# A change to a kernel

A Trainium2 kernel in raw Bass. Each change is traced through the code before it is run; then its result is given, and at the end why.

## The inputs

From the reference program:

~~~python
D_MODEL = 1024
BATCH = 1
SEQ = 256
DEPTH = 1
DEC_BATCH = 8
DEC_SEQ = 1
PAST_LEN = 2048
PAGE_SIZE = 128
D_MIX = D_MODEL
D_ATTN = D_MIX // 2
D_CONV = D_MIX - D_ATTN
HEAD_DIM = 64
N_HEADS = D_ATTN // HEAD_DIM
CONV_W = 3
MOBA_BLOCK = 256
MOBA_TOPK = 3
D_FF = 2816
FFN_CONV_W = 3
Q_CHUNK = 16
LN_EPS = 1e-5
DEEPNORM_ALPHA = (2.0 * DEPTH) ** 0.25
DEEPNORM_BETA = (8.0 * DEPTH) ** -0.25
D_IN_PROJ = 3 * D_ATTN + 3 * D_CONV
SPLITS = (D_ATTN, 2 * D_ATTN, 3 * D_ATTN, 3 * D_ATTN + D_CONV, 3 * D_ATTN + 2 * D_CONV)
kernel_name = "hymba_moba_shortconv_convffn_deepnorm_step"
_drawn_inputs = setup_inputs
def setup_inputs(seed: int = 0) -> dict:
    key = jax.random.key(seed)
    ks = jax.random.split(key, 20)
    n_pages = PAST_LEN // PAGE_SIZE
    n_phys = (DEC_BATCH * n_pages * 5) // 4
    f32 = jnp.float32
    x_prompt = jax.random.normal(ks[0], (BATCH, SEQ, D_MODEL), f32)
    x_sample = jax.random.normal(ks[1], (DEC_BATCH, DEC_SEQ, D_MODEL), f32)
    cache_k = jax.random.normal(ks[2], (DEPTH, n_phys, PAGE_SIZE, N_HEADS, HEAD_DIM), f32)
    cache_v = jax.random.normal(ks[3], (DEPTH, n_phys, PAGE_SIZE, N_HEADS, HEAD_DIM), f32) * DEEPNORM_BETA
    state_conv = jax.random.normal(ks[4], (DEPTH, DEC_BATCH, CONV_W - 1, D_CONV), f32)
    state_ffn_conv = jax.random.normal(ks[5], (DEPTH, DEC_BATCH, FFN_CONV_W - 1, 2 * D_FF), f32) * DEEPNORM_BETA
    page_table = jax.random.permutation(ks[6], n_phys)[:DEC_BATCH * n_pages].reshape(DEC_BATCH, n_pages).astype(jnp.int32)
    col_scale = jnp.concatenate([jnp.ones((2 * D_ATTN,), f32), jnp.full((D_ATTN,), DEEPNORM_BETA, f32),
                                 jnp.ones((3 * D_CONV,), f32)])
    w_in = jax.random.normal(ks[7], (DEPTH, D_MODEL, D_IN_PROJ), f32) * D_MODEL ** -0.5 * col_scale
    w_conv = jax.random.normal(ks[8], (DEPTH, CONV_W, D_CONV), f32) * CONV_W ** -0.5
    w_out = jax.random.normal(ks[9], (DEPTH, D_MIX, D_MODEL), f32) * D_MIX ** -0.5 * DEEPNORM_BETA
    ln1_g = 1.0 + 0.02 * jax.random.normal(ks[10], (DEPTH, D_MODEL), f32)
    ln1_b = 0.02 * jax.random.normal(ks[11], (DEPTH, D_MODEL), f32)
    w_ffn_up = jax.random.normal(ks[12], (DEPTH, D_MODEL, 2 * D_FF), f32) * D_MODEL ** -0.5 * DEEPNORM_BETA
    w_ffn_conv = jax.random.normal(ks[13], (DEPTH, FFN_CONV_W, 2 * D_FF), f32) * FFN_CONV_W ** -0.5
    w_ffn_down = jax.random.normal(ks[14], (DEPTH, D_FF, D_MODEL), f32) * D_FF ** -0.5 * DEEPNORM_BETA
    ln2_g = 1.0 + 0.02 * jax.random.normal(ks[15], (DEPTH, D_MODEL), f32)
    ln2_b = 0.02 * jax.random.normal(ks[16], (DEPTH, D_MODEL), f32)
    return {"x_prompt": x_prompt, "x_sample": x_sample, "cache_k": cache_k, "cache_v": cache_v,
            "state_conv": state_conv, "state_ffn_conv": state_ffn_conv, "page_table": page_table,
            "w_in": w_in, "w_conv": w_conv, "w_out": w_out, "ln1_g": ln1_g, "ln1_b": ln1_b,
            "w_ffn_up": w_ffn_up, "w_ffn_conv": w_ffn_conv, "w_ffn_down": w_ffn_down,
            "ln2_g": ln2_g, "ln2_b": ln2_b}
def setup_inputs(seed=0):
    import zlib
    import numpy as np
    out = dict(_drawn_inputs(seed))
    spreads = {}
    factors = {'ln1_g': 7.962, 'ln1_b': 7.743, 'ln2_g': 8.131, 'ln2_b': 8.153}
    for name, (base, spread) in spreads.items():
        noise = np.random.default_rng([zlib.crc32(name.encode()), seed]).standard_normal(out[name].shape)
        drawn = base * np.exp(spread * noise) if base else spread * noise
        out[name] = __import__('jax').numpy.asarray(drawn.astype(out[name].dtype))
    for name, factor in factors.items():
        out[name] = (out[name] * factor).astype(out[name].dtype)
    return out
~~~

## The kernel

This version passes the check below. Parts that the changes do not touch are left out, as marked.

~~~python
from contextlib import ExitStack
import numpy as np
import concourse.bass as bass
from concourse import mybir
ALU = mybir.AluOpType
ACT = mybir.ActivationFunctionType
AX = mybir.AxisListType
F32 = mybir.dt.float32
I32 = mybir.dt.int32
P = 128
D = 1024
KT = D // P
NPR = 256
NS = 8
R = NPR + NS
NH, DH = 8, 64
DA = NH * DH
NPAGE, PAGE = 16, 128
NBLK = 8
TOPK = 3
PAST = NPAGE * PAGE
FF = 2816
FT = FF // P
ALPHA = 2.0 ** 0.25
EPS = 1e-5
ZW = 2 + NPR + 3 * NS
UW = ZW - 2
TAIL = NPR - 2
NTAIL = R - TAIL
GP = 4
SLOTS = NPAGE // GP
FAR = 1.0e30
BIG = -1.0e30
STATE_ROWS = 2 * NS
STACK = STATE_ROWS + 3
def build(nc, x_prompt, x_sample, cache_k, cache_v, state_conv, state_ffn_conv, page_table,
          w_in, w_conv, w_out, ln1_g, ln1_b, w_ffn_up, w_ffn_conv, w_ffn_down, ln2_g, ln2_b,
          c_ident, c_dist, c_bias, c_slope, c_diag, c_head, c_tie, c_sel,
          y_prompt, y_sample, k_prompt, v_prompt, conv_prompt, ffn_conv_prompt,
          k_sample, v_sample, conv_sample, ffn_conv_sample):
    n_phys = cache_k.shape[1]
    pages_k = cache_k.rearrange("l n t h d -> (l n) t (h d)")
    pages_v = cache_v.rearrange("l n t h d -> (l n) t (h d)")
    win = w_in[0].rearrange("(k p) n -> p k n", p=P)
    wout = w_out[0].rearrange("(k p) n -> p k n", p=P)
    wup = w_ffn_up[0].rearrange("(k p) n -> p k n", p=P)
    wdown = w_ffn_down[0].rearrange("(k p) n -> p k n", p=P)
    ctx = ExitStack()
    with ctx:
        def sb(name, shape, dt=F32):
            return ctx.enter_context(nc.sbuf_tensor(name, shape, dt))[:]
        def sem(name):
            return ctx.enter_context(nc.semaphore(name))
        ident = sb("ident", [P, P])
        ones = sb("ones", [P, P])
        dist = sb("dist", [P, 3 * P])
        alibi = sb("alibi", [P, NPAGE, NH])
        slope = sb("slope", [P, NH])
        diag = sb("diag", [P, DA])
        headmask = sb("headmask", [P, 2])
        tie = sb("tie", [P, NBLK, NBLK], I32)
# ... lines 62 to 70 left out
        KV = sb("KV", [P, SLOTS * GP * DA])
        zbuf = sb("zbuf", [P, 24 * R])
        qk = sb("qk", [P, 2, NS * DA])
        T = sb("T", [P, NS, NPAGE + 1, NH])
# ... lines 75 to 85 left out
        ownT = sb("ownT", [P, 4 * NS, 2])
        Pw = sb("Pw", [P, 2, NPAGE + 1, 32])
        OM = sb("OM", [P, 2, DA])
# ... lines 89 to 106 left out
        prod = qk[:, 1, :].rearrange("p (u n) -> p u n", u=2)
# ... lines 108 to 111 left out
        Z = KV[:, 2 * FT * P:2 * FT * P + 4 * ZW].rearrange("p (s n) -> p s n", s=4)
        U = KV[:, 2 * FT * P + 4 * ZW:2 * FT * P + 8 * ZW].rearrange("p (s n) -> p s n", s=4)
# ... lines 114 to 121 left out
        ps = ctx.enter_context(nc.psum_tensor("ps", [P, 8, 512], F32))[:]
# ... lines 123 to 127 left out
        s_const = sem("const_landed")
        s_x = sem("x_landed")
        s_stack = sem("stack_landed")
        s_pt = sem("pages_landed")
        s_win = [sem(f"win_landed{i}") for i in range(2)]
        s_kv = [sem(f"kv_landed{i}") for i in range(SLOTS)]
        s_ones = sem("ones_set")
        s_zero = sem("padding_zeroed")
        s_xps = sem("x_transposed")
        s_xc = sem("x_copied")
        s_stps = sem("stack_transposed")
        s_std = sem("stack_copied")
        s_lnps, s_lnT = sem("ln_transposed"), sem("ln_copied")
        s_z = sem("z_product")
        s_ze = sem("z_copied")
        s_qsps, s_qs = sem("q_rows_ps"), sem("q_rows")
        s_qbps, s_qb = sem("q_broadcast_ps"), sem("q_broadcast")
        s_kused, s_vused = sem("k_slot_used"), sem("v_slot_used")
        s_red = sem("scores_summed")
        s_dve = sem("dve_chain")
        s_pool = sem("pool_chain")
        s_own, s_ownps, s_ownT = sem("own_products"), sem("own_ps"), sem("own_scores")
        s_gps = sem("gate_sums_ps")
        s_pm, s_pmps = sem("token_max"), sem("token_max_ps")
        s_dg, s_mps = sem("max_diag"), sem("max_broadcast_ps")
        s_sh, s_ex = sem("scores_shifted"), sem("probs_ready")
        s_sm, s_dps = sem("prob_sums"), sem("denominators_ps")
        s_soft = sem("denominators_inverted")
        s_rowps, s_rowcp = sem("kv_rows_ps"), sem("kv_rows_copied")
        s_ch, s_cvT = sem("mixer_gated"), sem("mixer_done")
        s_ctps, s_ctail = sem("mixer_tail_ps"), sem("mixer_tail")
        s_pw = sem("p_normalised")
        s_om = sem("pv_masked")
        s_ot, s_otc = sem("sample_out_ps"), sem("sample_out_copied")
        s_stg = sem("heads_staged")
        s_sc, s_scm = sem("head_scores"), sem("head_scores_masked")
        s_hm, s_nm, s_he = sem("head_raw_max"), sem("head_max"), sem("head_exp")
# ... lines 165 to 186 left out
        def states(t, n):
            return t[:, n, 0:STATE_ROWS].rearrange("p (b k) -> p b k", k=2)
        def tap(t, n, k):
            return t[:, n, STATE_ROWS + k:STATE_ROWS + k + 1]
        def new_cols(z):
            return z[:, NPR + 4:ZW:3]
        block = ctx.enter_context(nc.Block())
        @block.sync
        def _(sp):
# ... lines 196 to 200 left out
            def load(pages, b, s):
                _, ids = nc.values_load_multi_w_load_instructions(
                    pt[0:1, bass.ds(b * NPAGE + GP * s, GP)], engines=[mybir.EngineType.SP],
                    min_val=0, max_val=n_phys - 1)
                for g in range(GP):
                    sp.dma_start(kv[:, s, g, :],
                                 pages[bass.ds(ids[g], 1)].rearrange("o t d -> (o t) d")).then_inc(s_kv[s], 16)
            load(pages_k, 0, 0)
            sp.dma_start(rows, x_prompt[0].rearrange("(r p) d -> p r d", p=P)).then_inc(s_x, 16)
# ... lines 210 to 217 left out
            for dst, src in ((dist, c_dist), (alibi, c_bias), (slope, c_slope), (diag, c_diag),
                             (headmask, c_head), (tie, c_tie),
                             (lnr[0:8, :], ln1_g.rearrange("o (k p) -> (o k) p", p=P)),
                             (lnr[8:16, :], ln1_b.rearrange("o (k p) -> (o k) p", p=P))):
                sp.dma_start(dst, src).then_inc(s_const, 16)
            sp.dma_start(ffn_conv_sample[0, :, 0, :], state_ffn_conv[0, :, 1, :]).then_inc(s_out, 16)
            sp.dma_start(conv_sample[0, :, 0, :], state_conv[0, :, 1, :]).then_inc(s_out, 16)
            with sp.Fori(1, NS) as b:
                for s in range(SLOTS):
                    sp.wait_ge(s_kused, b * SLOTS + (s + 1 - SLOTS))
                    load(pages_k, b, s)
            for s in range(SLOTS):
                sp.wait_ge(s_kused, (NS - 1) * SLOTS + s + 1)
                load(pages_v, 0, s)
            with sp.Fori(1, NS) as b:
                for s in range(SLOTS):
                    sp.wait_ge(s_vused, b * SLOTS + (s + 1 - SLOTS))
                    load(pages_v, b, s)
            sp.wait_ge(s_rowcp, 6)
            kvr = rows.rearrange("p r (w d) -> p r w d", w=2)
            for w, (dst, dsts) in enumerate(((k_prompt, k_sample), (v_prompt, v_sample))):
                sp.dma_start(dst[0, 0].rearrange("(r p) h d -> p r (h d)", p=P), kvr[:, :, w, :]).then_inc(s_kvo, 16)
                sp.dma_start(dsts[0].rearrange("b t h d -> (b t) (h d)"),
                             srows[0:NS, w * DA:(w + 1) * DA]).then_inc(s_kvo, 16)
            sp.wait_ge(s_pw, 1)
            sp.dma_start(g2, ln2_g[0].partition_broadcast(P)).then_inc(s_g2, 16)
# ... lines 244 to 247 left out
            def load_up(u, s):
                half = w2[s][:, 0:KT * 2 * P].rearrange("p (k a n) -> p k a n", k=KT, a=2)
                for a in range(2):
                    sp.dma_start(half[:, :, a, :], wup[:, :, bass.ds(u * P + a * FF, P)]).then_inc(s_wu[s], 16)
            sp.wait_ge(s_vused, NS * SLOTS)
            for s in range(2):
                load_up(s, s)
# ... lines 255 to 261 left out
            with sp.Fori(1, KT // 2) as j:
                for s in range(2):
                    sp.wait_ge(s_dn, 2 * j + (s - 1))
                    sp.dma_start(w2[s].rearrange("p (k n) -> p k n", k=FT),
                                 wdown[:, :, bass.ds(j * 2 * P + s * P, P)]).then_inc(s_wd[s], 16)
            sp.wait_ge(s_ut, 11)
            sp.dma_start(ffn_conv_prompt[0, 0], uprows[0:2, :]).then_inc(s_out, 16)
# ... lines 269 to 278 left out
        def _(pool):
            steps = 0
            def chain(ins):
                nonlocal steps
                steps += 1
                ins.then_inc(s_pool, 1)
                pool.wait_ge(s_pool, steps)
            nc.gpsimd.memset(xsP, 0.0).then_inc(s_pad, 1)
            nc.gpsimd.memset(ones, 1.0).then_inc(s_ones, 1)
            nc.gpsimd.memset(nhalf, -0.5).then_inc(s_zero, 1)
            nc.gpsimd.memset(Pw, 0.0).then_inc(s_zero, 1)
# ... lines 290 to 310 left out
            with pool.Fori(0, 4) as t:
                nc.gpsimd.tensor_copy(stage[:, 0, :], zT[:, bass.ds(t, 1), 0:NPR].rearrange("p o n -> p (o n)")).then_inc(s_stg, 1)
                nc.gpsimd.tensor_copy(stage[:, 1, :], zT[:, bass.ds(t + 4, 1), 0:NPR].rearrange("p o n -> p (o n)")).then_inc(s_stg, 1)
                nc.gpsimd.tensor_copy(vstage, kvr[:, :, 1, bass.ds(t * P, P)]).then_inc(s_stg, 1)
                pool.wait_ge(s_ho, 2 * t + 2)
            pool.wait_ge(s_vused, NS * SLOTS)
            nc.gpsimd.memset(Z[:, :, 0:2], 0.0).then_inc(s_zs, 1)
            def deviations(first):
                for r in range(3):
                    n = P if r < 2 else NS
                    pool.wait_ge(s_var, first + r + 1)
                    chain(nc.gpsimd.tensor_scalar(mv[0:n, r, 1:2], mv[0:n, r, 1:2], EPS, None, ALU.add))
                    nc.gpsimd.tensor_tensor(rstd[0:n, r:r + 1], mv[0:n, r, 1:2], nhalf[0:n, :], ALU.pow).then_inc(s_rstd, 1)
            deviations(0)
            with pool.Fori(0, FT // 2) as j:
                for q in range(4):
                    pool.wait_ge(s_cv, 4 * j + (q + 1))
                    src = stT[:, bass.ds(2 * j + (q // 2 + q % 2 * FT), 1), 0:STATE_ROWS].rearrange("p o (b k) -> p (o b) k", k=2)
                    dst = Z[:, q, 2 + NPR:ZW].rearrange("p (b k) -> p b k", k=3)[:, :, 0:2]
                    nc.gpsimd.tensor_copy(dst, src).then_inc(s_zs, 1)
            deviations(3)
        @block.scalar
        def _(act):
            def load_win(c):
                act.dma_start(wring[:, c % 2, :].rearrange("p (k n) -> p k n", k=KT),
                              win[:, :, c * 512:(c + 1) * 512]).then_inc(s_win[c % 2], 16)
            load_win(0)
            for b in range(NS):
                if b == 2:
                    load_win(1)
                act.wait_ge(s_qbps, b + 1)
                nc.scalar.activation(qb[:, b, :], ps[:, 4 + b % 2, :], ACT.Copy).then_inc(s_qb, 1)
            act.wait_ge(s_stps, 1)
            nc.scalar.activation(stT[:, 0:24, :].rearrange("p n r -> p (n r)"), ps[:, 0, 0:24 * STACK], ACT.Copy).then_inc(s_std, 1)
            act.wait_ge(s_stps, 2)
            nc.scalar.activation(stT[:, 24:48, :].rearrange("p n r -> p (n r)"), ps[:, 1, 0:24 * STACK], ACT.Copy).then_inc(s_std, 1)
            for k in range(KT):
                act.wait_ge(s_xps, k + 1)
                nc.scalar.activation(xT[:, k, :], ps[:, (2 + k) % 4, 0:R], ACT.Copy).then_inc(s_xc, 1)
            def z_tile(n):
                act.wait_ge(s_z, n + 1)
                nc.scalar.activation(zT[:, n, :], ps[:, n % 4, 0:R], ACT.Copy).then_inc(s_ze, 1)
            for n in range(4):
                z_tile(n)
            for c in range(1, 6):
                if c + 1 < 6:
                    act.wait_ge(s_z, 4 * c)
                    load_win(c + 1)
                for n in range(4 * c, 4 * c + 4):
                    z_tile(n)
            act.wait_ge(s_z, 24)
            act.dma_start(wr_out, wout).then_inc(s_wo, 16)
            kvr = rows.rearrange("p r (w d) -> p r w d", w=2)
            for n in range(6):
                act.wait_ge(s_rowps, n + 1)
                if n < 4:
                    nc.scalar.activation(kvr[:, n // 2, n % 2, :], ps[:, n % 4, :], ACT.Copy).then_inc(s_rowcp, 1)
                else:
                    nc.scalar.activation(srows[0:NS, (n - 4) * DA:(n - 3) * DA], ps[0:NS, n % 4, :], ACT.Copy).then_inc(s_rowcp, 1)
            act.wait_ge(s_ownps, 1)
            own = T[:, :, NPAGE, :].rearrange("p b (t s) -> p t b s", s=2)
            for t in range(4):
                nc.scalar.activation(own[:, t], ps[:, 4, 16 * t:16 * t + 16].rearrange("p (b s) -> p b s", s=2),
                                     ACT.Copy).then_inc(s_ownT, 1)
            def exponentials(x):
                act.wait_ge(s_sh, x + 1)
                nc.scalar.activation(T[:, 4 * x:4 * x + 4], T[:, 4 * x:4 * x + 4], ACT.Exp, scale=0.125).then_inc(s_ex, 1)
            exponentials(0)
            act.wait_ge(s_ctps, 1)
            nc.scalar.activation(ctail, ps[0:NTAIL, 2, :], ACT.Copy).then_inc(s_ctail, 1)
            exponentials(1)
            act.sem_inc(s_otc, 1)
            with act.Fori(0, 4) as i:
                for s in range(2):
                    act.wait_ge(s_nm, 2 * i + s + 1)
                    for r, (a, b) in enumerate(((0, P), (P, 3 * P))):
                        nc.scalar.activation(hs[:, s, a:b], hs[:, s, a:b], ACT.Exp, bias=hst[:, s, 1, r:r + 1], scale=0.125,
                                             accum_out=hst[:, s, 2, r:r + 1]).then_inc(s_he, 1)
                for s in range(2):
                    act.wait_ge(s_htp, 2 * i + s + 1)
                    nc.scalar.activation(hT[:, s, :], ps[:, 1 + s, 0:3 * P], ACT.Copy).then_inc(s_ht, 1)
                act.wait_ge(s_ho, 2 * i + 2)
                nc.scalar.activation(catT[:, bass.ds(i, 1), 0:NPR].rearrange("p o n -> p (o n)"),
                                     ps[:, 3, 0:NPR], ACT.Copy).then_inc(s_hoc, 1)
                act.wait_ge(s_ot, i + 2)
                nc.scalar.activation(catT[:, 0:4, bass.ds(2 * i + NPR, 2)],
                                     ps[:, 0, 0:8].rearrange("p (t s) -> p t s", s=2), ACT.Copy).then_inc(s_otc, 1)
            for m in range(KT):
                act.wait_ge(s_b1, m + 1)
                nc.scalar.activation(x1T[:, m, :], ps[:, m % 4, 0:R], ACT.Identity, bias=lnT[:, 8 + m:9 + m],
                                     scale=lnT[:, m:m + 1]).then_inc(s_x1, 1)
            act.sem_inc(s_uz, 4)
            with act.Fori(0, FT // 2) as j:
                for s in range(2):
                    for a in range(2):
                        q = 2 * s + a
                        act.wait_ge(s_cv, 4 * j + (q + 1))
                        act.wait_ge(s_u, 4 * j + (q + 1))
                        bank = ps[:, q, :]
                        nc.scalar.activation(Z[:, q, 2:2 + NPR], bank[:, 0:NPR], ACT.Copy)
                        nc.scalar.activation(new_cols(Z[:, q, :]), bank[:, NPR:R], ACT.Copy)
                        nc.scalar.activation(uptail[:, bass.ds(2 * j + (s + a * FT), 1), :].rearrange("p o n -> p (o n)"),
                                             bank[:, TAIL:R], ACT.Copy).then_inc(s_uz, 1)
                    act.wait_ge(s_cv, 4 * j + (2 * s + 2 + 4))
                    nc.scalar.activation(U[:, 2 * s, 0:UW], U[:, 2 * s, 0:UW], ACT.Silu).then_inc(s_si, 1)
            for c in range(11):
                act.wait_ge(s_utps, c + 1)
                nc.scalar.activation(uprows[:, 512 * c:512 * c + 512], ps[0:NTAIL, 4 + c % 4, :], ACT.Copy).then_inc(s_ut, 1)
        @block.vector
        def _(dve):
            steps = 0
            def chain(ins):
                nonlocal steps
                steps += 1
                ins.then_inc(s_dve, 1)
                dve.wait_ge(s_dve, steps)
            dve.wait_ge(s_pad, 1)
            dve.wait_ge(s_xsps, 1)
            nc.vector.tensor_copy(xsP[:, :, 0:NS], ps[:, 6, 0:KT * NS].rearrange("p (k b) -> p k b", k=KT)).then_inc(s_xsP, 1)
            dve.wait_ge(s_qsps, 1)
            nc.vector.tensor_copy(qs, ps[:, 7, :]).then_inc(s_qs, 1)
            q4 = qb.rearrange("p b (o d) -> p b o d", o=1)
            def token_scores(first, end):
                with dve.Fori(first, end) as b:
                    dve.wait_ge(s_qb, b + 1)
                    q = q4[:, bass.ds(b, 1)].rearrange("p b o d -> p (b o) d").to_broadcast([P, GP, DA])
                    for s0 in (0, 2):
                        for s in (s0, s0 + 1):
                            dve.wait_ge(s_kv[s], 16 * GP * b + 16 * GP)
                            dve.wait_ge(s_red, SLOTS * b + (s + 1))
                            nc.vector.tensor_tensor(prod[:, s % 2, :].rearrange("p (g d) -> p g d", g=GP), kv[:, s], q,
                                                    ALU.mult).then_inc(s_kused, 1)
                        for s in (s0, s0 + 1):
                            dve.wait_ge(s_kused, SLOTS * b + (s + 1))
                            dst = T[:, bass.ds(b, 1), GP * s:GP * s + GP, :].rearrange("p o g h -> p (o g h)")
                            nc.vector.tensor_reduce(dst, prod[:, s % 2, :].rearrange("p (m d) -> p m d", d=DH), AX.X, ALU.add)\
                                .then_inc(s_red, 1)
            def softmax(x):
                Th = T[:, 4 * x:4 * x + 4]
                dve.wait_ge(s_gps, x + 1)
                for b in range(4):
                    src = ps[:, 4, P * b:P * b + P].rearrange("p (k two h) -> p k h two", two=2, h=NH)
                    last = nc.vector.tensor_reduce(gate[:, :, b, :], src, AX.X, ALU.add)
                chain(last)
                gflat = gate.rearrange("p k b h -> p k (b h)")
                gi = gflat.rearrange("p k (m o) -> p k m o", o=1).to_broadcast([P, NBLK, 32, NBLK])
                gj = gate.rearrange("p k b h -> p (b h) k").rearrange("p (o m) k -> p o m k", o=1)\
                    .to_broadcast([P, NBLK, 32, NBLK])
                nc.vector.tensor_tensor(cgt, gj, gi, ALU.is_gt)
                chain(nc.vector.tensor_tensor(cge, gj, gi, ALU.is_ge))
                tb = tie.rearrange("p i (o j) -> p i o j", o=1).to_broadcast([P, NBLK, 32, NBLK])
                chain(nc.vector.copy_predicated(cgt, tb, cge))
                chain(nc.vector.tensor_reduce(rank.rearrange("p k b h -> p k (b h)"), cgt, AX.X, ALU.add))
                chain(nc.vector.tensor_scalar(rank, rank, TOPK - 0.5, BIG, ALU.is_gt, ALU.mult))
                past = Th[:, :, 0:NPAGE, :].rearrange("p b g h -> p b (g h)")
                al = alibi.rearrange("p g h -> p (g h)").rearrange("p (o m) -> p o m", o=1).to_broadcast([P, 4, P])
                chain(nc.vector.tensor_tensor(past, past, al, ALU.add))
                for b in range(4):
                    pb = Th[:, b, 0:NPAGE, :].rearrange("p (k two) h -> p k two h", two=2)
                    rb = rank[:, :, b, :].rearrange("p k (o h) -> p k o h", o=1).to_broadcast([P, NBLK, 2, NH])
                    last = nc.vector.tensor_tensor(pb, pb, rb, ALU.add)
                if x == 0:
                    dve.wait_ge(s_ownT, 4)
                chain(last)
                nc.vector.tensor_reduce(smax.rearrange("p (b h) -> p b h", b=4), Th.rearrange("p b g h -> p b h g"),
                                        AX.X, ALU.max).then_inc(s_pm, 1)
                dve.wait_ge(s_pmps, x + 1)
                chain(nc.vector.tensor_reduce(m32, ps[0:32, 5, 0:P], AX.X, ALU.max))
                nc.vector.tensor_scalar(dg32, ident[0:32, 0:32], m32[:, 0:1], None, ALU.mult).then_inc(s_dg, 1)
                dve.wait_ge(s_mps, x + 1)
                mb = ps[:, 5, P:P + 32].rearrange("p (b o h) -> p b o h", b=4, o=1).to_broadcast([P, 4, NPAGE + 1, NH])
                nc.vector.tensor_tensor(Th, Th, mb, ALU.subtract).then_inc(s_sh, 1)
                dve.wait_ge(s_ex, x + 1)
                ow = Th[:, :, NPAGE, :]
                chain(nc.vector.tensor_tensor(ow, ow, ident[:, 4 * x:4 * x + 4].rearrange("p (b o) -> p b o", o=1)
                                              .to_broadcast([P, 4, NH]), ALU.mult))
                nc.vector.tensor_reduce(msum.rearrange("p (b h) -> p b h", b=4), Th.rearrange("p b g h -> p b h g"),
                                        AX.X, ALU.add).then_inc(s_sm, 1)
                dve.wait_ge(s_dps, x + 1)
                nc.vector.reciprocal(rden[:, x, :], ps[:, 5, 160:192]).then_inc(s_soft, 1)
                dve.wait_ge(s_soft, x + 1)
            dve.sem_inc(s_red, 2)
            token_scores(0, 3)
            dve.wait_ge(s_const, 16 * 8)
            dve.wait_ge(s_lnps, 1)
            nc.vector.tensor_copy(lnT, ps[:, 6, 0:16]).then_inc(s_lnT, 1)
            dve.wait_ge(s_ze, 8)
            chain(nc.vector.tensor_tensor(qkT, zT[:, 0:4, NPR:R], zT[:, 4:8, NPR:R], ALU.mult))
            nc.vector.tensor_tensor(
                ownT, qkT.rearrange("p t b -> p (t b)").rearrange("p (m o) -> p m o", o=1).to_broadcast([P, 32, 2]),
                headmask.rearrange("p (o s) -> p o s", o=1).to_broadcast([P, 32, 2]), ALU.mult).then_inc(s_own, 1)
            token_scores(3, 6)
            dve.wait_ge(s_red, 2 + 6 * SLOTS)
            softmax(0)
            token_scores(6, NS)
            rd = rden.rearrange("p x (b o h) -> p (x b) o h", b=4, o=1)
            dve.wait_ge(s_zero, 3)
            dve.sem_inc(s_om, 2)
            def sample_weights(i):
                for s in range(2):
                    nc.vector.tensor_tensor(Pw[:, s, :, 0:NH], T[:, bass.ds(2 * i + s, 1)].rearrange("p o g h -> p (o g) h"),
                                            rd[:, bass.ds(2 * i + s, 1)].rearrange("p b o h -> p (b o) h")
                                            .to_broadcast([P, NPAGE + 1, NH]), ALU.mult).then_inc(s_pw, 1)
            def masked_values(i, s):
                dve.wait_ge(s_vused, 8 * i + (4 * s + 4))
                nc.vector.tensor_tensor(OM[:, s, :], ps[:, 6 + s, :], diag, ALU.mult).then_inc(s_om, 1)
            def head_probabilities(i):
                for s in range(2):
                    dve.wait_ge(s_sc, 2 * i + (s + 1))
                    nc.vector.scalar_tensor_tensor(hs[:, s, :], dist, slope[:, bass.ds(2 * i + s, 1)], ps[:, 4 + s, 0:3 * P],
                                                   ALU.mult, ALU.add).then_inc(s_scm, 1)
                for s in range(2):
                    dve.wait_ge(s_scm, 2 * i + (s + 1))
                    for r, (a, b) in enumerate(((0, P), (P, 3 * P))):
                        last = nc.vector.tensor_reduce(hst[:, s, 0, r:r + 1], hs[:, s, a:b], AX.X, ALU.max)
                    last.then_inc(s_hm, 1)
                for s in range(2):
# ... lines 528 to 549 left out
            def normalise(n, x, out, r, first):
                for c in range(2):
                    last = nc.vector.bn_stats(stats[0:n, r, c, :], x[:, c * 512:(c + 1) * 512])
                chain(last)
                nc.vector.bn_aggr(mv[0:n, r, :], stats[0:n, r, :, :]).then_inc(s_var, 1)
                dve.wait_ge(s_rstd, first + r + 1)
                return nc.vector.tensor_scalar(out, x, mv[0:n, r, 0:1], rstd[0:n, r:r + 1], ALU.subtract, ALU.mult)
# ... lines 557 to 567 left out
            with dve.Fori(0, FT // 2) as j:
                for s in range(2):
# ... lines 570 to 572 left out
                    for k in (2, 1, 0):
                        for a in range(2):
# ... lines 575 to 578 left out
                            else:
                                dve.wait_ge(s_c1, 8 * j + (4 * s + 2 * (1 - k) + a + 1))
                                ins = nc.vector.scalar_tensor_tensor(U[:, q, 0:UW], Z[:, q, k:k + UW], w, U[:, q, 0:UW],
                                                                     ALU.mult, ALU.add)
                            ins.then_inc(s_c1 if k else s_cv, 1)
                for s in range(2):
                    dve.wait_ge(s_si, 2 * j + (s + 1))
# ... lines 586 to 591 left out
            with dve.Fori(0, KT // 2) as j:
                for s in range(2):
                    dve.wait_ge(s_dn, 2 * j + (s + 1))
                    nc.vector.scalar_tensor_tensor(rT[:, bass.ds(2 * j + s, 1), :].rearrange("p o n -> p (o n)"),
                                                   x1T[:, bass.ds(2 * j + s, 1), :].rearrange("p o n -> p (o n)"),
                                                   ALPHA, ps[:, s, 0:R], ALU.mult, ALU.add).then_inc(s_r2, 1)
            dve.wait_ge(s_g2, 32)
            for r, (n, x, out) in enumerate(row_tiles):
                dve.wait_ge(s_n2, r + 1)
                chain(normalise(n, x.rearrange("p c n -> p (c n)"), out, r, 3))
                chain(nc.vector.tensor_tensor(out, out, g2[0:n, :], ALU.mult))
                nc.vector.tensor_tensor(out, out, b2[0:n, :], ALU.add).then_inc(s_y, 1)
        @block.tensor
        def _(pe):
            def product(out, lhs, rhs, first=True, last=True):
                n = len(lhs)
                for k in range(n):
                    ins = nc.tensor.matmul(out, lhs[k], rhs[k], start=first and k == 0, stop=last and k == n - 1)
                return ins
            def turn(out, in_, n=P):
                return nc.tensor.transpose(out, in_, ident[0:n, 0:n])
            pe.wait_ge(s_id, 16)
            pe.wait_ge(s_xs, 16)
            for k in range(KT):
                ins = turn(ps[:, 6, k * NS:(k + 1) * NS], srows[0:NS, k * P:(k + 1) * P], NS)
            ins.then_inc(s_xsps, 1)
            pe.wait_ge(s_xsP, 1)
            pe.wait_ge(s_win[0], 16)
            w_q = wring[:, 0, :].rearrange("p (k n) -> p k n", k=KT)
            for k in range(KT):
                g = k % 4
                ins = nc.tensor.matmul(ps[32 * g:32 * g + 32, 7, :], xsP[:, k, :], w_q[:, k, :], start=k < 4, stop=k >= 4)
            ins.then_inc(s_qsps, 1)
            pe.wait_ge(s_qs, 1)
            pe.wait_ge(s_sel, 16)
            for b in range(NS):
                if b >= 2:
                    pe.wait_ge(s_qb, b - 1)
                nc.tensor.matmul(ps[:, 4 + b % 2, :], sel[:, b:b + 1].to_broadcast([P, P]), qs,
                                 start=True, stop=True).then_inc(s_qbps, 1)
            pe.wait_ge(s_stack, 64)
            for n in range(48):
                ins = turn(ps[:, n // 24, n % 24 * STACK:(n % 24 + 1) * STACK], stack[:, n * P:(n + 1) * P], STACK)
                if n % 24 == 23:
                    ins.then_inc(s_stps, 1)
            pe.wait_ge(s_x, 16)
            for k in range(KT):
# ... lines 639 to 642 left out
                for r in range(2):
                    turn(ps[:, (2 + k) % 4, r * P:(r + 1) * P], rows[:, r, k * P:(k + 1) * P])
                turn(ps[:, (2 + k) % 4, NPR:R], srows[0:NS, k * P:(k + 1) * P], NS).then_inc(s_xps, 1)
            pe.wait_ge(s_xc, KT)
            x_tiles = [xT[:, k, :] for k in range(KT)]
            def chunk(c):
                w = wring[:, c % 2, :].rearrange("p (k n) -> p k n", k=KT)
                pe.wait_ge(s_win[c % 2], 16 * (c // 2 + 1))
                for i in range(4):
                    n = 4 * c + i
                    if n >= 4:
                        pe.wait_ge(s_ze, n - 3)
                    product(ps[:, n % 4, 0:R], [w[:, k, i * P:(i + 1) * P] for k in range(KT)], x_tiles).then_inc(s_z, 1)
            chunk(0)
            chunk(1)
            pe.wait_ge(s_const, 16 * 8)
            pe.wait_ge(s_xsP, 1)
            turn(ps[:, 6, 0:16], lnr, 16).then_inc(s_lnps, 1)
            for c in range(2, 6):
                chunk(c)
            for n in range(6):
                if n < 4:
                    pe.wait_ge(s_ze, 21 + n)
                else:
                    pe.wait_ge(s_rowcp, n - 3)
                cols = slice(n // 2 * P, n // 2 * P + P) if n < 4 else slice(NPR, R)
                m = P if n < 4 else NS
                for t in range(4):
                    ins = turn(ps[0:m, n % 4, t * P:(t + 1) * P], zT[:, 4 + 4 * (n % 2) + t, cols])
                ins.then_inc(s_rowps, 1)
            pe.wait_ge(s_ones, 1)
            pe.wait_ge(s_own, 1)
            pe.wait_ge(s_qb, NS)
            nc.tensor.matmul(ps[:, 4, 0:64], ones, ownT.rearrange("p m s -> p (m s)"), start=True, stop=True)\
                .then_inc(s_ownps, 1)
            pe.wait_ge(s_ownT, 4)
            def gate_sums(x):
                pe.wait_ge(s_red, 16 * (x + 1) + 2)
                nc.tensor.matmul(ps[:, 4, :], ones, T[:, 4 * x:4 * x + 4, 0:NPAGE, :].rearrange("p b g h -> p b (g h)"),
                                 start=True, stop=True).then_inc(s_gps, 1)
            def softmax_sums(x):
                pe.wait_ge(s_pm, x + 1)
                turn(ps[0:32, 5, 0:P], smax).then_inc(s_pmps, 1)
                pe.wait_ge(s_dg, x + 1)
                nc.tensor.matmul(ps[:, 5, P:P + 32], ones[0:32, :], dg32, start=True, stop=True).then_inc(s_mps, 1)
                pe.wait_ge(s_sm, x + 1)
                nc.tensor.matmul(ps[:, 5, 160:192], ones, msum, start=True, stop=True).then_inc(s_dps, 1)
            gate_sums(0)
            softmax_sums(0)
            pe.wait_ge(s_ch, 4)
            pe.wait_ge(s_rowcp, 3)
            for t in range(4):
                ins = turn(ps[0:NTAIL, 2, t * P:(t + 1) * P], zT[:, 20 + t, TAIL:R])
            ins.then_inc(s_ctps, 1)
            gate_sums(1)
            pe.wait_ge(s_ctail, 1)
            pe.wait_ge(s_rowcp, 6)
            pe.sem_inc(s_ot, 1)
            def values(i, s):
                pe.wait_ge(s_pw, 2 * i + (s + 1))
                pe.wait_ge(s_om, 2 * i + (s + 1))
                for sl in range(SLOTS):
                    pe.wait_ge(s_kv[sl], 32 * GP * i + 16 * GP * (NS + s + 1))
                    for g in range(GP):
                        ins = nc.tensor.matmul(ps[32 * g:32 * g + 32, 6 + s, :], Pw[:, s, GP * sl + g, :], kv[:, sl, g, :],
                                               start=sl == 0, stop=sl == SLOTS - 1 and g > 0)
                    if sl == SLOTS - 1:
                        ins = nc.tensor.matmul(ps[0:32, 6 + s, :], Pw[0:NS, s, NPAGE, :], srows[0:NS, DA:2 * DA],
                                               start=False, stop=True)
                    ins.then_inc(s_vused, 1)
            def head_scores(i):
                pe.wait_ge(s_stg, 3 * i + 3)
                for s in range(2):
                    h = slice(64 * s, 64 * s + 64)
                    nc.tensor.matmul(ps[:, 4 + s, 0:P], stage[h, 0, 0:P], stage[h, 1, 0:P], start=True, stop=True)
                    nc.tensor.matmul(ps[:, 4 + s, P:3 * P], stage[h, 0, P:NPR], stage[h, 1, :], start=True, stop=True)\
                        .then_inc(s_sc, 1)
            def outputs(i):
                for s in range(2):
                    pe.wait_ge(s_hp, 2 * i + (s + 1))
                    for n in range(3):
                        ins = turn(ps[:, 1 + s, n * P:(n + 1) * P], hs[:, s, n * P:(n + 1) * P])
                    ins.then_inc(s_htp, 1)
                for s in range(2):
                    pe.wait_ge(s_ht, 2 * i + (s + 1))
                    out = ps[64 * s:64 * s + 64, 3, 0:NPR]
                    v = [vstage[:, r, 64 * s:64 * s + 64] for r in range(2)]
                    nc.tensor.matmul(out, v[0], hT[:, s, 0:NPR], start=True, stop=False)
                    nc.tensor.matmul(out[:, P:NPR], v[1], hT[:, s, NPR:3 * P], start=False, stop=True).then_inc(s_ho, 1)
                pe.wait_ge(s_otc, i + 1)
                for s in range(2):
                    pe.wait_ge(s_om, 2 * i + (s + 1 + 2))
                    for t in range(4):
                        ins = nc.tensor.matmul(ps[:, 0, 2 * t + s:2 * t + s + 1], OM[:, s, t * P:(t + 1) * P], ones[:, 0:1],
                                               start=True, stop=True)
                ins.then_inc(s_ot, 1)
            values(0, 0)
            softmax_sums(1)
# ... lines 741 to 759 left out
            def to_rows(done):
                for bank, c0, n in ((4, 0, P), (6, P, P), (2, NPR, NS)):
                    for m in range(KT):
                        ins = turn(ps[0:n, bank + m // 4, m % 4 * P:(m % 4 + 1) * P], rT[:, m, c0:c0 + n])
                    ins.then_inc(done, 1)
            pe.wait_ge(s_r1, KT)
            to_rows(s_n1)
# ... lines 767 to 784 left out
            for c in range(11):
                if c >= 4:
                    pe.wait_ge(s_ut, c - 3)
                for n in range(4 * c, 4 * c + 4):
                    ins = turn(ps[0:NTAIL, 4 + c % 4, n % 4 * P:(n % 4 + 1) * P], uptail[:, n, :])
                ins.then_inc(s_utps, 1)
            pe.wait_ge(s_f, FT)
            with pe.Fori(0, KT // 2) as j:
# ... lines 793 to 807 left out
    own = np.where(d00 >= 0, d00, FAR)
# ... lines 809 to 825 left out
_INS = ["x_prompt", "x_sample", "cache_k", "cache_v", "state_conv", "state_ffn_conv", "page_table",
        "w_in", "w_conv", "w_out", "ln1_g", "ln1_b", "w_ffn_up", "w_ffn_conv", "w_ffn_down", "ln2_g", "ln2_b"]
_OUTS = [(1, NPR, D), (NS, 1, D), (1, 1, NPR, NH, DH), (1, 1, NPR, NH, DH), (1, 1, 2, DA), (1, 1, 2, 2 * FF),
         (1, NS, 1, NH, DH), (1, NS, 1, NH, DH), (1, NS, 2, DA), (1, NS, 2, 2 * FF)]
def kernel(**inputs):
# ... lines 831 to 836 left out
    for name, a in given.items():
        arrays[f"in_{name}"] = a
        args.append(nc.dram_tensor(f"in_{name}", a.shape, mybir.dt.from_np(a.dtype), kind="ExternalInput").ap())
    for i, shape in enumerate(_OUTS):
        args.append(nc.dram_tensor(f"out_{i}", shape, F32, kind="ExternalOutput").ap())
# ... lines 842 to 845 left out
~~~

## The check

Each version is built for the chip and then run in the instruction-level simulator with its race detector on. The run must end, and the outputs must be finite and agree with the reference within bounds. A version can fail by a data race, a semaphore race, a deadlock, NaN or inf, wrong values, a read of memory that it has not written, or a refusal by the build. The simulator fills memory that was never written with NaN and refuses most reads of bytes that still belong to an earlier tile.

## Change 1, to the kernel above

~~~diff
--- before.py
+++ after.py
@@ -29,6 +29,7 @@
 NTAIL = R - TAIL
 GP = 4
 SLOTS = NPAGE // GP
+GD = GP - 1
 FAR = 1.0e30
 BIG = -1.0e30
 STATE_ROWS = 2 * NS
@@ -143,7 +144,7 @@
         s_qsps, s_qs = sem("q_rows_ps"), sem("q_rows")
         s_qbps, s_qb = sem("q_broadcast_ps"), sem("q_broadcast")
         s_kused, s_vused = sem("k_slot_used"), sem("v_slot_used")
-        s_red = sem("scores_summed")
+        s_red, s_reda = sem("scores_summed_dve"), sem("scores_summed_act")
         s_dve = sem("dve_chain")
         s_pool = sem("pool_chain")
         s_own, s_ownps, s_ownT = sem("own_products"), sem("own_ps"), sem("own_scores")
@@ -340,6 +341,16 @@
                     load_win(1)
                 act.wait_ge(s_qbps, b + 1)
                 nc.scalar.activation(qb[:, b, :], ps[:, 4 + b % 2, :], ACT.Copy).then_inc(s_qb, 1)
+            def sum_products(b, s):
+                act.wait_ge(s_kused, SLOTS * b + (s + 1))
+                for g in range(GD, GP):
+                    for h in range(NH):
+                        x = prod[:, s % 2, g * DA + h * DH:g * DA + (h + 1) * DH]
+                        dst = T[:, bass.ds(b, 1), GP * s + g, h:h + 1].rearrange("p o h -> p (o h)")
+                        ins = nc.scalar.activation(x, x, ACT.Copy, accum_out=dst)
+                ins.then_inc(s_reda, 1)
+            sum_products(0, 0)
+            sum_products(0, 1)
             act.wait_ge(s_stps, 1)
             nc.scalar.activation(stT[:, 0:24, :].rearrange("p n r -> p (n r)"), ps[:, 0, 0:24 * STACK], ACT.Copy).then_inc(s_std, 1)
             act.wait_ge(s_stps, 2)
@@ -350,14 +361,15 @@
             def z_tile(n):
                 act.wait_ge(s_z, n + 1)
                 nc.scalar.activation(zT[:, n, :], ps[:, n % 4, 0:R], ACT.Copy).then_inc(s_ze, 1)
-            for n in range(4):
-                z_tile(n)
-            for c in range(1, 6):
-                if c + 1 < 6:
+            sum_products(0, 2)
+            sum_products(0, 3)
+            for c in range(6):
+                if 1 <= c < 5:
                     act.wait_ge(s_z, 4 * c)
                     load_win(c + 1)
-                for n in range(4 * c, 4 * c + 4):
-                    z_tile(n)
+                for i in range(4):
+                    z_tile(4 * c + i)
+                    sum_products(c + 1, i)
             act.wait_ge(s_z, 24)
             act.dma_start(wr_out, wout).then_inc(s_wo, 16)
             kvr = rows.rearrange("p r (w d) -> p r w d", w=2)
@@ -367,6 +379,8 @@
                     nc.scalar.activation(kvr[:, n // 2, n % 2, :], ps[:, n % 4, :], ACT.Copy).then_inc(s_rowcp, 1)
                 else:
                     nc.scalar.activation(srows[0:NS, (n - 4) * DA:(n - 3) * DA], ps[0:NS, n % 4, :], ACT.Copy).then_inc(s_rowcp, 1)
+            for i in range(SLOTS):
+                sum_products(NS - 1, i)
             act.wait_ge(s_ownps, 1)
             own = T[:, :, NPAGE, :].rearrange("p b (t s) -> p t b s", s=2)
             for t in range(4):
@@ -438,12 +452,14 @@
                         for s in (s0, s0 + 1):
                             dve.wait_ge(s_kv[s], 16 * GP * b + 16 * GP)
                             dve.wait_ge(s_red, SLOTS * b + (s + 1))
+                            dve.wait_ge(s_reda, SLOTS * b + (s + 1))
                             nc.vector.tensor_tensor(prod[:, s % 2, :].rearrange("p (g d) -> p g d", g=GP), kv[:, s], q,
                                                     ALU.mult).then_inc(s_kused, 1)
                         for s in (s0, s0 + 1):
                             dve.wait_ge(s_kused, SLOTS * b + (s + 1))
-                            dst = T[:, bass.ds(b, 1), GP * s:GP * s + GP, :].rearrange("p o g h -> p (o g h)")
-                            nc.vector.tensor_reduce(dst, prod[:, s % 2, :].rearrange("p (m d) -> p m d", d=DH), AX.X, ALU.add)\
+                            dst = T[:, bass.ds(b, 1), GP * s:GP * s + GD, :].rearrange("p o g h -> p (o g h)")
+                            nc.vector.tensor_reduce(dst, prod[:, s % 2, 0:GD * DA].rearrange("p (m d) -> p m d", d=DH),
+                                                    AX.X, ALU.add)\
                                 .then_inc(s_red, 1)
             def softmax(x):
                 Th = T[:, 4 * x:4 * x + 4]
@@ -490,6 +506,7 @@
                 nc.vector.reciprocal(rden[:, x, :], ps[:, 5, 160:192]).then_inc(s_soft, 1)
                 dve.wait_ge(s_soft, x + 1)
             dve.sem_inc(s_red, 2)
+            dve.sem_inc(s_reda, 2)
             token_scores(0, 3)
             dve.wait_ge(s_const, 16 * 8)
             dve.wait_ge(s_lnps, 1)
@@ -501,8 +518,10 @@
                 headmask.rearrange("p (o s) -> p o s", o=1).to_broadcast([P, 32, 2]), ALU.mult).then_inc(s_own, 1)
             token_scores(3, 6)
             dve.wait_ge(s_red, 2 + 6 * SLOTS)
+            dve.wait_ge(s_reda, 2 + 6 * SLOTS)
             softmax(0)
             token_scores(6, NS)
+            dve.wait_ge(s_reda, 2 + NS * SLOTS)
             rd = rden.rearrange("p x (b o h) -> p (x b) o h", b=4, o=1)
             dve.wait_ge(s_zero, 3)
             dve.sem_inc(s_om, 2)
@@ -678,6 +697,7 @@
             pe.wait_ge(s_ownT, 4)
             def gate_sums(x):
                 pe.wait_ge(s_red, 16 * (x + 1) + 2)
+                pe.wait_ge(s_reda, 16 * (x + 1) + 2)
                 nc.tensor.matmul(ps[:, 4, :], ones, T[:, 4 * x:4 * x + 4, 0:NPAGE, :].rearrange("p b g h -> p b (g h)"),
                                  start=True, stop=True).then_inc(s_gps, 1)
             def softmax_sums(x):
~~~

### Trace

1. The diff, in order.
 - `GD = GP - 1` is 3.
 - `s_reda` is a new semaphore beside `s_red`.
 - ACT gains `sum_products(b, s)`: it waits on `s_kused`, makes 8 Copy activations over `prod[:, s % 2, 1536:2048]`, writes sums to `T[:, b, 4s+3, h]`, and increments `s_reda` once.
 - Calls are placed: (0,0),(0,1) after the `qb` copies; (0,2),(0,3) after the `xT` copies; (c+1, i) after each `z_tile(4c+i)`; (7, i) after the row copies. The z loop is rewritten.
 - DVE's multiply gains a wait on `s_reda`; its reduce shrinks to groups 0..2.
 - DVE primes `s_reda` by 2 and waits on it before `softmax(0)` and after `token_scores(6, NS)`.
 - PE's `gate_sums` waits on `s_reda`.

2. New operands. `x` is a [128, 64] fp32 slice of `prod`, which is SBUF (`qk[:, 1, :]`, 4096 elements split in two of 2048). With g = 3 and h = 7 it ends at 3*512 + 512 = 2048, inside the half. `dst` is [128, 1] in `T`, also SBUF. ScalarE reads and writes SBUF, and the Trainium skill gives ACTIVATE an accumulator output that sums the fp32 results along the free dimension. `accum_out` already appears with Exp in this kernel, into the same `hst` cells on each trip. Sums of 64 products land in the cell the reduce used to fill: slot s, group g is page 4s+g. The split is 24 cells by DVE and 8 by ACT, 32 in all, so `T`'s page cells for one slot are covered.

3. Do the ACT writes overlap the DVE reduce? The reduce reads `prod[:, s % 2, 0:GD * DA]`, columns 0..1535; ACT rewrites 1536..2047 in place. They are disjoint, and so are the `T` cells.

4. Reuse of a `prod` half. The multiply for (b, s) waits for `s_red` and `s_reda` at 4b+s+1. With 2 primed, that means 4b+s-1 sums done, that is, every slot up to two before. For (0,2): 3, so sum (0,0) is done, which is the last user of half 0. For (2,3): 12, so ten sums, through (2,1). The half is free. The increment sits on the eighth activation only; ScalarE's queue is strict FIFO by the Trainium skill's PSUM page, and the same form stands in the passing code, where only the `uptail` activation carries `s_uz`. That order is needed, and one increment per slot matches the count.

5. Can priming race with the waits? `dve.sem_inc(s_reda, 2)` precedes the first multiply, and ACT's first increment needs `s_kused >= 1`, which that multiply supplies. The values are ordered.

6. The rewritten z loop. Formerly `load_win(2..5)` ran for c = 1..4 after `s_z >= 4c`; `if 1 <= c < 5` gives the same four loads with the same waits. All 24 tiles keep their order. The weights side is unchanged.

7. Progress, first trips. ACT does the eight `qb` copies, then sum (0,0) waiting for `s_kused >= 1`. DVE's (0,0) multiply needs `s_qb >= 1`, `s_kv[0] >= 64` and the primed counts, so it runs. Sum (0,1) needs 2, likewise. The x copies need only PE. Sums (0,2),(0,3) need 3 and 4, available once sums (0,0),(0,1) are done. Key reloads on SP wait only on `s_kused`.

8. Progress, c = 0 and c = 1. Sums for b = 1 and b = 2 need `s_kused` 5..12. `token_scores(0, 3)` supplies exactly 12 and needs nothing from later z tiles. PE's chunk 1 waits `s_ze` 1..4, met as ACT alternates a tile and a sum. After b = 2, DVE waits for `s_lnps` (PE after chunk 1) and `s_ze >= 8`. ACT's tile 7 comes before sum (2,3), whose 12th multiply DVE has already issued. Both sides go on.

9. Progress, c = 2, 3, 4. Sums for b = 3, 4, 5 need `s_kused` 13..24, from `token_scores(3, 6)`, entered after `s_ze >= 8` and the own products. Chunks 2 to 4 have their weights from `load_win`. Sum (5,3) follows tile 19 and needs 24. That count is reached.

10. Progress, c = 5. ACT does `z_tile(20)`, making `s_ze` 21, then `sum_products(6, 0)`, which is `act.wait_ge(s_kused, 25)`. Which instruction makes 25? DVE has issued 6*4 = 24 multiplies; the next are in `token_scores(6, NS)`, which stands after `softmax(0)`. `softmax(0)` begins with `dve.wait_ge(s_gps, 1)`. So the question is whether PE can reach `gate_sums(0)` while ACT is held.

11. PE after its chunks enters the row loop: `pe.wait_ge(s_ze, 21 + n)` for n < 4. n = 0 needs 21, met. n = 1 needs 22, which is `z_tile(21)`, and that lies behind sum (6,0) in ACT's program. PE stops there. `gate_sums(0)` lies after this loop, after `s_ownps`, and after `pe.wait_ge(s_ownT, 4)`, whose increments ACT also makes later still. (Chunk 5's last tile needs `s_ze >= 20`, met, so PE does get that far.)

12. The cycle is therefore closed: ACT waits for `s_kused` 25 from DVE; DVE waits for `s_gps` 1 from PE; PE waits for `s_ze` 22 from ACT. No other printed line increments `s_kused`, `s_gps` or `s_ze`, and ACT's in-order stream cannot pass the wait. DVE's earlier wait `s_reda >= 26` is met by 24 sums plus 2, so it does not alter the picture. Before the change ACT had no wait on `s_kused`, so tiles 20..23 ran freely.

13. Remaining places. Sums (7, i) need `s_kused` 29..32, also after `softmax(0)`, and stand before ACT's `s_ownps` wait and own copies, which `gate_sums(0)` needs through `s_ownT`. That placement makes a second cycle of the same kind. The aliases of `qk` and `kvr`, in left-out lines, do not bear on this. `gate_sums(1)` at 34 would match 32 sums plus 2.

14. Weighing. Operands, counts and buffer reuse hold; the accumulator form is the only lesser doubt. The cycle of step 12 depends on no timing and is met on every schedule, after b = 5's scores. The forecast is that the kernel stops with ACT, DVE and PE each waiting on another.

Verdict before the run: it deadlocks (chance of passing: 3 in 100).

### Result

The version deadlocked.

~~~text
DeadlockException: Deadlock detected!
simulate(): machine quiescent with 77 timeline(s) still parked — deadlock:
  core 0 I-1177: parked on SemWait { wait: SyncWait { sync_type: semaphore, id: 125, ant_name: Some("z_copied"), wait_mode: sem_ge_imm, wait_value: Some(22), wait_reg: None }, receive_overhead_ns: 35 }
  core 0 I-1687: parked on SemWait { wait: SyncWait { sync_type: semaphore, id: 130, ant_name: Some("k_slot_used"), wait_mode: sem_ge_imm, wait_value: Some(25), wait_reg: None }, receive_overhead_ns: 8 }
[cut]
~~~

## Trying a fix

Step 12 names this cycle: `z_copied` at 22 is the count that PE's `pe.wait_ge(s_ze, 21 + n)` needs, and `k_slot_used` parked at 25 is `sum_products(6, 0)` on ACT. The message is cut there. Step 13's `sum_products(NS - 1, i)` repeats the slip; both batches belong after `exponentials(0)`.

~~~diff
--- before.py
+++ after.py
@@ -370,5 +370,6 @@
                 for i in range(4):
                     z_tile(4 * c + i)
-                    sum_products(c + 1, i)
+                    if c < 5:
+                        sum_products(c + 1, i)
             act.wait_ge(s_z, 24)
             act.dma_start(wr_out, wout).then_inc(s_wo, 16)
@@ -380,6 +381,4 @@
                 else:
                     nc.scalar.activation(srows[0:NS, (n - 4) * DA:(n - 3) * DA], ps[0:NS, n % 4, :], ACT.Copy).then_inc(s_rowcp, 1)
-            for i in range(SLOTS):
-                sum_products(NS - 1, i)
             act.wait_ge(s_ownps, 1)
             own = T[:, :, NPAGE, :].rearrange("p b (t s) -> p t b s", s=2)
@@ -391,4 +390,7 @@
                 nc.scalar.activation(T[:, 4 * x:4 * x + 4], T[:, 4 * x:4 * x + 4], ACT.Exp, scale=0.125).then_inc(s_ex, 1)
             exponentials(0)
+            for b in range(6, NS):
+                for i in range(SLOTS):
+                    sum_products(b, i)
             act.wait_ge(s_ctps, 1)
             nc.scalar.activation(ctail, ps[0:NTAIL, 2, :], ACT.Copy).then_inc(s_ctail, 1)
~~~

ACT's last service to `softmax(0)` is `exponentials(0)`, so DVE can then issue the multiplies that take `s_kused` from 24 to 32. Its first two there need `s_reda` 25 and 26, already supplied; the rest follow the moved sums. All 32 sums plus 2 still make 34 for `gate_sums(1)`. The remaining risk is a left-out alias of `prod` guarded only by `s_red`, which no longer covers ACT's share. Chance of passing: 80 in 100.

The patched version passed the check.

The run confirms that the wait cycle is gone and that no second fault shows under the check; it was not run on a chip. The patch cures the fault by order alone: all 32 sums stay on ACT. It gives up interleaving the b = 6 sums with `z_tile(20)` to `z_tile(23)`, and the `ctail` copy now stands behind eight sums. The forecast's `prod` alias was a guess at left-out lines.

## Why change 1 failed

The deciding rule is in the code: each engine's program runs in order, and no other printed line makes the increments of the cycle. Before the change ACT had no wait on `s_kused`, so tiles 21 to 23 never waited for a score multiply. A chip would hang too (not run); the Trainium skill's page on debugging hangs lists an unsatisfiable set of semaphore waits as a cause.

The trace in hindsight. Steps 10 to 12 decided it, and they hold: the counts 25 and 22 and the `s_gps` link recount correctly. They rest on printed lines and on the left-out lines making none of the cycle's increments, which the two parked waits bear out.

Step 13's second cycle (the b = 7 sums, needing 29 to 32, ahead of the own copies) was real by the code, though masked here by the first. The patched version does not have it, as those sums follow `exponentials(0)`.

The patched version keeps the accumulator form of step 2 and the single increment of step 4, so the check accepts both. For the first seven activations the trace rests on queue order alone, and no run on a chip tested it.

To carry over. When part of a reduction moves to another engine's in-order program, find for each new wait the instruction that makes its count, and check that nothing ahead of that instruction depends on work standing behind the wait; here, try the first trip after each phase change such as `softmax(0)`.
